# A change to a kernel

A Trainium2 kernel in raw Bass. Each change is traced through the code before it is run; then its result is given, and at the end why.

## The inputs

From the reference program:

~~~python
D_MODEL = 1024
BATCH = 1
SEQ = 256
DEPTH = 1
RW_HEAD_DIM = 64
RW_WIDTH = D_MODEL // 2
RW_HEADS = RW_WIDTH // RW_HEAD_DIM
RW_DECAY_RANK = 64
RW_ICLR_RANK = 64
RW_GATE_RANK = 128
RW_GN_EPS = 64e-5
RET_QK_DIM = 64
RET_QK_WIDTH = D_MODEL // 2
RET_HEADS = RET_QK_WIDTH // RET_QK_DIM
RET_V_DIM = 2 * RET_QK_DIM
RET_V_WIDTH = RET_HEADS * RET_V_DIM
RET_CHUNK = 128
ROPE_BASE = 10000.0
RET_GN_EPS = 1e-5
D_FF = 2816
CONV_WIDTH = 3
RMS_EPS = 1e-6
RW_SIZES = (RW_WIDTH, RW_WIDTH, RW_WIDTH, RW_DECAY_RANK, RW_ICLR_RANK, RW_GATE_RANK)
RET_SIZES = (RET_QK_WIDTH, RET_QK_WIDTH, RET_V_WIDTH, RET_V_WIDTH)
RW_COLS = sum(RW_SIZES)
RET_COLS = sum(RET_SIZES)
IN_SIZES = (RW_COLS, RET_COLS, D_MODEL, D_MODEL)
IN_COLS = sum(IN_SIZES)
D_PLE = 256
D_MIX = 2 * D_MODEL
GM_WIDTH = D_MIX // 2
GM_HEADS = 8
GM_HEAD_DIM = GM_WIDTH // GM_HEADS
GM_CHUNK = 128
SSM_WIDTH = D_MIX - GM_WIDTH
SSM_HEAD_DIM = 64
SSM_HEADS = SSM_WIDTH // SSM_HEAD_DIM
SSM_GROUPS = 2
def setup_inputs(seed=0):
    out = dict(first_inputs(seed))
    for name, value in second_inputs(seed + 1).items():
        if name != "x":
            out[name + "_2"] = value
    return out
def setup_inputs(seed=0):
    import zlib
    import numpy as np
    out = dict(_drawn_inputs(seed))
    spreads = {}
    factors = {'rw_w2': 8.0,
     'rw_lnx_b': 8.0,
     'ffn_conv_b': 6.462,
     'gm_ln_g_2': 5.082,
     'gm_ln_b_2': 35.112,
     'conv_b_2': 5.285,
     'ffn2_norm_2': 2.736,
     'ple_norm_2': 18.365,
     'ple_b_gate_2': 64.0}
    for name, (base, spread) in spreads.items():
        noise = np.random.default_rng([zlib.crc32(name.encode()), seed]).standard_normal(out[name].shape)
        drawn = base * np.exp(spread * noise) if base else spread * noise
        out[name] = jnp.asarray(drawn.astype(out[name].dtype))
    for name, factor in factors.items():
        out[name] = (out[name] * factor).astype(out[name].dtype)
    return out
~~~

## The kernel

This version passes the check below. Parts that the changes do not touch are left out, as marked.

~~~python
from contextlib import ExitStack
import numpy as np
import concourse.bass as bass
from concourse import mybir
F32 = mybir.dt.float32
F32R = mybir.dt.float32r
I32 = mybir.dt.int32
ACT = mybir.ActivationFunctionType
ALU = mybir.AluOpType
AX_X = mybir.AxisListType.X
P = 128
T = 256
D = 1024
KD = D // P
NHALF = T // P
# ... lines 16 to 23 left out
RING = 4
UNIT = 2048
STREAM = (
    ("rw", RW_COLS // 256), ("ret", RET_COLS // 256), ("gates", 2 * D // 256),
    ("branch_rw", 2), ("branch_ret", 4), ("mix_out", 4), ("conv_up", 2 * PAIRS), ("conv_down", PAIRS),
    ("ffn1_up", 2 * PAIRS), ("ffn1_down", PAIRS), ("v", 4), ("u", 4), ("xbc", XBC // 256), ("z", 4),
    ("mix2_out", 8),
    ("ffn2_up", 2 * PAIRS), ("ffn2_down", PAIRS), ("ple_gate", 4), ("ple_proj", 1),
)
FIRST = {}
UNITS = 0
for _name, _n in STREAM:
    FIRST[_name] = UNITS
    UNITS += _n
AGAIN = {
    "dt_adt": ("rw_sq", 1), "dt_cs": ("rw_kk0", 1), "dt_e": ("rw_norm", 1), "dt_ecs": ("rw_normrt", 1),
    "dt_mm": ("rw_rk", 1), "dt_na": ("rw_abkr", 1), "dt_used": ("rw_bonus", 1), "dt_whi": ("rw_gnv", 1),
    "dt_wlo": ("rw_gnrt", 1), "gm_mix": ("rw_yn", 1), "gm_ms": ("rw_yg", 1), "gm_rt": ("rw_yhi", 1),
    "gm_sq": ("rw_init", 1), "gm_v": ("rw_lora", 2), "gm_var": ("rw_css", 2), "gm_wt": ("rw_sums", 2),
    "gm_wtc": ("rw_z", 3), "gm_y": ("rw_e", 3), "gm_ya": ("rw_sw", 4), "ssm_att": ("rw_as", 4),
    "ssm_bmc": ("rw_g", 2), "ssm_cb": ("rw_v", 2), "ssm_diff": ("rw_fd", 14), "ssm_exp": ("rw_tr", 2),
    "ssm_min": ("rw_l", 1), "ssm_ms": ("rw_lt", 2), "ssm_off": ("rw_xa", 1), "ssm_row": ("rw_xac", 2),
    "ssm_rt": ("rw_f", 7), "ssm_sq": ("rw_up", 3), "ssm_state": ("rw_xmv", 1), "ssm_stc": ("rw_w", 2),
# ... lines 47 to 56 stand in the diff
for _step in WEAVE:
    BEFORE[_step] = _n
    _n += WEAVE[_step]
assert _n == 4 * (12 + 8 + 2), _n
WEAVE_2 = {"xs": 4, "bm": 4, "st": 4, "row": 4, "a0": 3, "a1": 3, "a2": 2, "a3": 0, "f0": 4, "f1": 4}
BEFORE_2 = {}
_n = 0
for _step in WEAVE_2:
    BEFORE_2[_step] = _n
    _n += WEAVE_2[_step]
assert _n == 4 * (4 + 4), _n
COLS = (
    ("mix_pre", 8), ("ffn_pre", 8), ("mu", 14), ("w0", 4), ("a0", 4), ("k_k", 4), ("k_a", 4),
    ("r_k", 4), ("lnx_w", 4), ("lnx_b", 4), ("conv1_w", 3 * 44), ("conv1_b", 44), ("ffn1", 8),
    ("mix2", 8), ("gm_b", 8), ("gm_out", 8), ("conv2_w", 4 * 12), ("conv2_b", 12), ("ssm", 8),
    ("ffn2", 8), ("ple", 8),
)
COL = {}
NCOL = 0
for _name, _n in COLS:
    COL[_name] = NCOL
    NCOL += _n
ROWS = ("mix_post", "ffn_post", "gm_ln_g", "gm_ln_b", "ple_b", "final")
# ... lines 80 to 122 left out
def two_layers(nc, io, out):
# ... lines 124 to 141 left out
    with ctx:
        def sb(name, shape, dt=F32, scope=ctx):
            return scope.enter_context(nc.sbuf_tensor(name, shape, dt))
        sems = {}
        def sem(name):
            name = AGAIN.get(name, (name, 0))[0]
# ... lines 148 to 151 left out
        x_hi = sb("x_hi", [P, KD, T], F32R)
        x_lo = sb("x_lo", [P, KD, T], F32R)
# ... lines 154 to 178 left out
        pm = sb("pm", [P, 14, T], F32, ra)
# ... lines 180 to 216 left out
        lt = pm[:, 8:12, :].rearrange("p a (b n) -> p (a b) n", n=CHUNK)
        ys_v = pm[:, 8:12, :].rearrange("p (m a) n -> p m (a n)", m=2)
# ... lines 219 to 300 left out
        S = sem
        kc = io["consts"].rearrange("p (k n) -> p k n", n=P)
        block = ctx.enter_context(nc.Block())
        @block.sync
        def _(sp):
# ... lines 306 to 309 left out
            def load(u, it, nk, src):
                if u >= RING:
                    sp.wait_ge(unit_used, at(u - RING + 1, it, 4))
                dst = w_raw[:, u % RING, :].rearrange("p (k n) -> p k n", k=nk)
                sp.dma_start(dst, src).then_inc(raw_landed[u % RING], 16)
# ... lines 315 to 354 left out
        @block.gpsimd
        def _(pool):
# ... lines 357 to 363 left out
            def rsqrt(dst, src, ready, count, signal):
                pool.wait_ge(S(ready), count)
                pool.tensor_tensor(dst, src, norm_s[:, 12:12 + src.shape[-1]], ALU.pow).then_inc(S(signal), 1)
# ... lines 367 to 441 left out
            rsqrt(gm_s[:, 22:24], gm_s[:, 18:20], "gm_var", AGAIN["gm_var"][1] + 1, "gm_rt")
# ... lines 443 to 447 left out
            rsqrt(gm_s[:, 30:32], gm_s[:, 26:28], "gm_ms", AGAIN["gm_ms"][1] + 1, "gm_rt")
            rsqrt(dt_s[:, 11, 0, 12:16], dt_s[:, 11, 0, 4:8], "ssm_ms", AGAIN["ssm_ms"][1] + 1, "ssm_rt")
# ... lines 450 to 458 left out
        @block.tensor
        def _(pe):
            def mm3_t(dst, w_slot, c0, x_h, x_l, first, last):
                for n, (w, x) in enumerate(((w_hi, x_h), (w_hi, x_l), (w_lo, x_h))):
                    mm = pe.matmul(dst, w[:, w_slot, c0:c0 + P], x, start=(first and n == 0), stop=(last and n == 2))
                return mm
            def unit_t(u, it, nk, x_h, x_l, banks, part=None, ready=None):
                if not part:
                    pe.wait_ge(lo_split, at(u + 1, it, 4))
                tiles = [(c, k) for c in range(UNIT // nk // P) for k in range(nk)]
                for c, k in tiles if part is None else tiles[4 * part:4 * part + 4]:
# ... lines 470 to 473 left out
                if part in (None, 3):
                    mm.then_inc(unit_used, 1)
            def unit_r(u, it, nk, k0, ktotal, x_h, x_l, banks, part=None):
                if not part:
                    pe.wait_ge(lo_split, at(u + 1, it, 4))
                width = UNIT // nk
                tiles = [(k, m) for k in range(nk) for m in range(NHALF)]
                for k, m in tiles if part is None else tiles[part * nk // 2:(part + 1) * nk // 2]:
                    for c in range(width // 512):
                        for n, (x, w) in enumerate(((x_h, w_hi), (x_h, w_lo), (x_l, w_hi))):
                            o = k * width + c * 512
                            mm = pe.matmul(pb[banks[m][c]][:, :], x[:, k0 + k, m * P:(m + 1) * P],
                                           w[:, u % RING, o:o + 512], start=(k0 + k == 0 and n == 0),
                                           stop=(k0 + k == ktotal - 1 and n == 2))
                if part in (None, 3):
                    mm.then_inc(unit_used, 1)
            def fill(step):
                for n in range(BEFORE[step], BEFORE[step] + WEAVE[step]):
                    j, part = divmod(n, 4)
                    u = FIRST["ret"] + j
                    if part == 0:
                        def read(signal, count, unit):
                            assert 4 * (unit + 1) <= BEFORE[step], (step, j)
                            pe.wait_ge(S(signal), count)
                        if j < 12 and j % 2 == 0 and j >= 4:
                            read("ret_free", j // 2 - 1, j - 3)
                        elif 12 <= j < 16:
                            read("ret_free", 5 + (j - 12) // 2, 9 + (j - 12) // 2 * 2)
                        elif 16 <= j < 20:
                            read("gates_ev", j - 15, j - 4)
                        elif j >= 20:
                            pe.wait_ge(S("rw_done"), 1)
                            read("gates_ev", 6 + 2 * (j - 20), 17 + 2 * (j - 20))
                    if j < 12:
                        b = j // 2 % 2
                        unit_r(u, None, 4, 4 * (j % 2), 8, x_hi, x_lo, ((4 + 2 * b,), (5 + 2 * b,)), part)
                    elif j < 20:
                        unit_t(u, None, 8, x_hi, x_lo, (4 + j % 4,), part)
                    else:
                        unit_t(u, None, 4, yrw_hi, yrw_lo, (4 + 2 * (j - 20), 5 + 2 * (j - 20)), part)
            OUT = ((4, 5), (6, 7))
            def rows(name, ktotal, x_h, x_l, banks=OUT, ready=None):
                for j in range(dict(STREAM)[name]):
                    if ready:
                        ready(j)
                    unit_r(FIRST[name] + j, None, 2, 2 * j, ktotal, x_h, x_l, banks)
            def out_rows(name, ktotal, x_h, x_l, ready=None, first=0):
                units = dict(STREAM)[name]
                u = FIRST[name] + units - 2
                for j in range(first, units - 2):
                    if ready:
                        ready(j)
                    unit_r(FIRST[name] + j, None, 2, 2 * j, ktotal, x_h, x_l, OUT)
# ... lines 527 to 539 left out
                        mm.then_inc(S("half_out"), 1)
                mm.then_inc(unit_used, 2)
            def turn_normed(src, signal):
                for b in range(4):
                    for i in range(2):
                        for m in range(NHALF):
                            k = 2 * b + i
                            tr = pe.transpose(pb[b][:, i * T + m * P:i * T + (m + 1) * P],
                                              src[:, m, k * P:(k + 1) * P], ident)
                    tr.then_inc(S(signal), 1)
            def norm(n):
                for m in range(NHALF):
                    pe.wait_ge(S("norm_xn"), 2 * n + m + 1)
                    for k in range(KD):
                        tr = pe.transpose(pb[k // 2][:, k % 2 * T + m * P:k % 2 * T + (m + 1) * P],
                                          xn[:, m, k * P:(k + 1) * P], ident)
                        if m and k % 2:
                            tr.then_inc(S("norm_tr"), 1)
            def normed(n):
                return lambda k: pe.wait_ge(S("norm_lo"), 8 * n + max(k + 1, 2))
            pe.wait_ge(S("consts_landed"), 32)
            norm(0)
            for j in range(7):
# ... lines 563 to 568 stand in the diff
            def low_rank(first_bank, left, right):
                for t in range(4):
                    mm = pe.matmul(pb[first_bank + t // 2][:, t % 2 * T:t % 2 * T + T], left[:, t * P:(t + 1) * P],
                                   right, start=True, stop=True)
                mm.then_inc(S("rw_z"), 1)
            def head_sums(first_bank, src):
                for t in range(4):
                    mm = pe.matmul(pb[first_bank + t // 2][:, t % 2 * T:t % 2 * T + T], consts[:, KIND["heads"], :],
                                   src[:, t, :], start=True, stop=True)
                mm.then_inc(S("rw_sums"), 1)
            low_rank(0, small_w[0:64, 0, :], act_w[0:64, 0, :])
            pe.wait_ge(S("rw_sq"), 1)
            head_sums(2, t2)
            fill("low_rank")
            pe.wait_ge(S("rw_sw"), 4)
            low_rank(0, small_w[64:128, 0, :], pm[64:128, 12, :])
            pe.wait_ge(S("rw_norm"), 1)
            low_rank(2, small_w[:, 1, :], act_w[:, 1, :])
            fill("norms")
            def by_token(src, first_bank):
                for m in range(NHALF):
                    for t in range(4):
                        tr = pe.transpose(pb[first_bank + m][:, t * P:(t + 1) * P], src[:, t, m * P:(m + 1) * P],
# ... lines 592 to 594 left out
            by_token(pm[:, 8:12, :], 2).then_inc(S("rw_tr"), 2)
# ... lines 596 to 598 left out
            fill("keys")
# ... lines 600 to 622 left out
            def block(x):
                return lambda *a: of_block(x, *a)
# ... lines 625 to 631 left out
            fill("l")
            for j in range(LEVELS):
# ... lines 634 to 636 left out
                in_blocks(0, block(lm), block(xi) if j else eye).then_inc(S("rw_t"), 1)
                if j == 0:
                    pe.wait_ge(S("rw_v"), 2)
                    mm = against(2, pm[:, 4:8, :], a_f)
                elif j == 1:
                    pe.wait_ge(S("rw_fd"), 2)
                    mm = by_token(pm[:, 4:8, :], 2)
# ... lines 644 to 647 left out
                elif j == 4:
                    mm = in_blocks(2, block(gm), token(v_rm))
                else:
                    mm = against(2, b_f, pm[:, 0:4, :])
                mm.then_inc(S("rw_f"), 1)
                fill(f"t{j}")
# ... lines 654 to 657 left out
                if j < LEVELS - 1:
                    in_blocks(2, block(xt), block(tp))
                in_blocks(0, block(tp), block(xt)).then_inc(S("rw_x"), 1)
                if j == LEVELS - 1:
                    against(2, pm[:, 4:8, :], pm[:, 0:4, :]).then_inc(S("rw_f"), 1)
                fill(f"x{j}")
# ... lines 664 to 669 left out
            fill("xa")
            pe.wait_ge(S("rw_fd"), 14)
            in_blocks(2, block(xt), block(gm)).then_inc(S("rw_xmv"), 1)
            fill("xmv")
            pe.wait_ge(S("rw_w"), 2)
            pe.wait_ge(S("rw_xac"), 2)
            for c in range(4):
                m, e = divmod(c, 2)
                tok = slice(64 * e, 64 * e + 64)
                if c:
# ... lines 680 to 686 left out
                    fill(f"u{c}")
                    pe.wait_ge(S("rw_u"), c)
                if c < 3:
                    for q, t in HEADS:
                        dst = pb[0][64 * q:64 * q + 64, t * 64:t * 64 + 64]
                        pe.matmul(dst, of_token(b_rm, q, m, t, e), of_block(wv, q, m, t, e), start=True, stop=False)
                        mm = pe.matmul(dst, of_token(k_rm, q, m, t, e), of_token(v_rm, q, m, t, e), start=False,
                                       stop=True)
                    mm.then_inc(S("rw_s"), 1)
                    fill(f"s{c}")
            for q, m, t in BLOCKS:
                for e in range(2):
                    dst = pb[q][64 * e:64 * e + 64, (4 * m + t) * 64:(4 * m + t) * 64 + 64]
                    pe.matmul(dst, of_block(g2, q, m, t, e), of_token(v_rm, q, m, t, e), start=True, stop=False)
                    mm = pe.matmul(dst, of_block(g1, q, m, t, e), of_block(wv, q, m, t, e), start=False, stop=True)
            mm.then_inc(S("rw_yp"), 1)
            for q, t in HEADS:
                f = slice(64 * q, 64 * q + 64)
                for c in range(1, 4):
                    m, e = divmod(c, 2)
                    mm = pe.matmul(pb[2 + q][64 * e:64 * e + 64, (4 * m + t) * 64:(4 * m + t) * 64 + 64],
                                   pm[f, t, c * 64:c * 64 + 64], st[f, c, t, :], start=True, stop=True)
            mm.then_inc(S("rw_yp"), 1)
            fill("y")
            fill("y2")
# ... lines 712 to 718 left out
            fill("yt")
# ... lines 720 to 728 left out
            fill("qk")
# ... lines 730 to 746 left out
            fill("sc0")
            pe.wait_ge(S("ret_rc"), 1)
            for m in range(NHALF):
# ... lines 750 to 752 left out
                for h in range(8):
                    q, t = h % 2, h // 2
                    dst = pb[2 * m + q][:, t * P:(t + 1) * P]
                    mm = pe.matmul(dst, sco[:, q, t, :], vr_rm[:, m, h * P:(h + 1) * P], start=True, stop=not m)
                    if m:
                        mm = pe.matmul(dst, qd_f[64 * q:64 * q + 64, t, :], rstate[64 * q:64 * q + 64, t, :],
# ... lines 759 to 762 left out
                fill(f"o{m}")
            fill("stats")
# ... lines 765 to 772 left out
            fill("rest0")
            fill("rest1")
# ... lines 775 to 778 left out
            out_rows("mix_out", 8, x_hi, x_lo)
            def up_pairs(name, taken_gate, taken_val, n):
                def body(j, it):
                    pe.wait_ge(S(taken_val if j % 2 else taken_gate), at(j // 2 + 1, it, 2))
                    unit_t(FIRST[name] + j, it, 8, x_hi, x_lo, (j % 4,), ready=None if j else normed(n))
# ... lines 784 to 787 left out
            up_pairs("conv_up", "conv_gfree", "conv_vfree", 1)
            out_rows("conv_down", KF, h_hi, h_lo, ready=hidden_ready("conv"))
            norm(2)
            up_pairs("ffn1_up", "ffn1_gfree", "ffn1_hid", 2)
            out_rows("ffn1_down", KF, h_hi, h_lo, ready=hidden_ready("ffn1"))
            norm(3)
            def block(name, b, free):
                if free:
                    pe.wait_ge(S("uvz_free"), free)
                for j in (2 * b, 2 * b + 1):
                    unit_r(FIRST[name] + j, None, 4, 4 * (j % 2), 8, x_hi, x_lo, ((4 + 2 * b,), (5 + 2 * b,)))
            pe.wait_ge(S("norm_lo"), 32)
            block("v", 0, 0)
            block("v", 1, 0)
            pe.wait_ge(S("dt_wlo"), AGAIN["dt_wlo"][1] + 1)
            for m in range(NHALF):
                for k in range(KD):
                    for n, (x, w) in enumerate(((x_hi, w_dt_hi), (x_hi, w_dt_lo), (x_lo, w_dt_hi))):
                        mm = pe.matmul(pb[0][:, 16 * m:16 * m + 16], x[:, k, m * P:(m + 1) * P], w[:, k, :],
                                       start=(k == 0 and n == 0), stop=(k == KD - 1 and n == 2))
            mm.then_inc(S("dt_mm"), 1)
            pe.wait_ge(S("gm_small"), 48)
            for h in range(8):
# ... lines 811 to 824 stand in the diff
                                   vg_rm[:, m, h * P:(h + 1) * P], start=True, stop=True)
                mm.then_inc(S("gm_mix"), 1)
            for j in range(6):
                if j < 4:
                    pe.wait_ge(S("uvz_free"), 3 + j // 2)
                else:
                    pe.wait_ge(S("xbc_taps"), 6 * (j - 3))
                unit_t(FIRST["xbc"] + j, None, 8, x_hi, x_lo, (4 + j % 4,))
            pe.wait_ge(S("gm_y"), AGAIN["gm_y"][1] + 1)
            turn_normed(u_rm, "gm_tr")
            def fill_2(step):
                for n in range(BEFORE_2[step], BEFORE_2[step] + WEAVE_2[step]):
                    j, part = divmod(n, 4)
# ... lines 838 to 845 stand in the diff
                            pe.wait_ge(S("uvz_free"), 6)
                        unit_r(FIRST["mix2_out"] + j - 4, None, 2, 2 * (j - 4), 16, y2_hi, y2_lo, OUT, part)
            fill_2("xs")
            pe.wait_ge(S("gm_lo"), 8)
            pe.wait_ge(S("xbc_silu"), 6)
            for m in range(NHALF):
                for t in range(8):
                    tr = pe.transpose(pb[2 * m + t // 4][:, t % 4 * P:(t % 4 + 1) * P], xbc_f[:, t, m * P:(m + 1) * P],
                                      ident)
                tr.then_inc(S("ssm_tr"), 1)
            fill_2("bm")
            pe.wait_ge(S("ssm_xrm"), 2)
            for g in range(2):
                tr = pe.transpose(pb[0][:, g * P:(g + 1) * P], xbc_f[:, 8 + g, 0:P], ident)
            tr.then_inc(S("ssm_tr"), 1)
            for m in range(NHALF):
                for g in range(2):
                    mm = pe.matmul(pb[1][:, (2 * m + g) * P:(2 * m + g + 1) * P], xbc_f[:, 8 + g, m * P:(m + 1) * P],
                                   xbc_f[:, 10 + g, m * P:(m + 1) * P], start=True, stop=True)
            mm.then_inc(S("ssm_cb"), 1)
            fill_2("st")
            pe.wait_ge(S("ssm_bmc"), AGAIN["ssm_bmc"][1] + 1)
            pe.wait_ge(S("ssm_xds"), AGAIN["ssm_xds"][1] + 1)
# ... lines 869 to 882 left out
            pe.wait_ge(S("ssm_stc"), AGAIN["ssm_stc"][1] + 2)
            for n in range(4):
                m, g = divmod(n, 2)
                if n < 3:
                    pe.wait_ge(S("ssm_diff"), AGAIN["ssm_diff"][1] + 2 * n + 2)
# ... lines 888 to 894 left out
                pe.wait_ge(S("ssm_att"), AGAIN["ssm_att"][1] + n + 1)
# ... lines 896 to 911 left out
            rows("ple_gate", 8, x_hi, x_lo)
# ... lines 913 to 919 left out
        @block.scalar
        def _(act):
# ... lines 922 to 927 left out
            def ahead(u):
                while nxt[0] < min(u + RING, UNITS):
                    split(nxt[0])
                    nxt[0] += 1
            def in_step(name, body):
                def step(j, it):
                    if it is None:
                        ahead(FIRST[name] + j)
# ... lines 936 to 941 left out
                ahead(FIRST[name] - 1)
                in_turns(act, units, step)
            def run_ahead(name, but=0):
                for j in range(dict(STREAM)[name] - but):
                    ahead(FIRST[name] + j)
# ... lines 947 to 966 left out
            def turned_hi(base, turned, banks, name, dst, signal):
                for k in range(8):
                    act.wait_ge(S(turned), base + k // 2 + 1)
                    act.activation(dst[:, k, :], bank(banks[k // 2], 2)[:, k % 2, :], ACT.Copy,
                                   scale=col(name, k)).then_inc(S(signal), 1)
            def norm_split(n, name):
                turned_hi(4 * n, "norm_tr", (0, 1, 2, 3), name, x_hi, "norm_hi")
# ... lines 974 to 978 left out
            ahead(-1)
# ... lines 980 to 986 left out
            ahead(FIRST["ret"] - 1)
            act.wait_ge(S("ret_trig"), 1)
            act.activation(trig[:, 4:6, :, :], trig[:, 2:4, :, :], ACT.Sin).then_inc(S("ret_sin"), 1)
            def block_copy(b, used, dst, func):
                for m in range(NHALF):
                    ins = act.activation(dst[:, m, :], pb[4 + 2 * (b % 2) + m][:, :], func)
                ins.then_inc(S(used), 1)
# ... lines 994 to 996 left out
            def behind(step):
                done = BEFORE[step] // 4
                while evacuated[0] < done:
                    j = evacuated[0]
                    if j >= 12 or j % 2:
                        act.wait_ge(unit_used, FIRST["ret"] + j + 1)
                    if j < 12 and j % 2:
                        block_copy(j // 2, "ret_free", ret_dst[j // 2], ACT.Copy if j < 8 else ACT.Silu)
                    elif 12 <= j < 20:
                        if j == 16:
                            act.wait_ge(S("rw_done"), 1)
                        dst = sig_rw if j < 16 else sig_ret
                        act.activation(dst[:, 2 * (j % 4):2 * (j % 4) + 2, :], bank(4 + j % 4, 2),
                                       ACT.Sigmoid).then_inc(S("gates_ev"), 1)
                    evacuated[0] += 1
                ahead(FIRST["ret"] + done)
            act.wait_ge(S("rw_pm"), 14)
            act.activation(act_w[0:64, 0, :], pm[0:64, 12, :], ACT.Tanh).then_inc(S("rw_lora"), 1)
            act.activation(act_w[:, 1, :], pm[:, 13, :], ACT.Sigmoid).then_inc(S("rw_lora"), 1)
            act.wait_ge(S("rw_kk0"), 1)
            act.activation(t2, t1[:, :, :], ACT.Square).then_inc(S("rw_sq"), 1)
            act.wait_ge(S("rw_z"), 1)
            for t in range(4):
                act.activation(sw[:, t, :], bank(t // 2, 2)[:, t % 2, :], ACT.Sigmoid,
                               bias=col("w0", t)).then_inc(S("rw_sw"), 1)
            act.wait_ge(S("rw_z"), 2)
            for t in range(4):
                act.activation(a_s[:, t, :], bank(t // 2, 2)[:, t % 2, :], ACT.Sigmoid,
                               bias=col("a0", t)).then_inc(S("rw_as"), 1)
            act.wait_ge(S("rw_norm"), 1)
            act.activation(t2, t2, ACT.Sqrt).then_inc(S("rw_normrt"), 1)
            behind("low_rank")
            act.wait_ge(S("rw_z"), 3)
            for b in range(2):
                act.activation(g_t[:, 2 * b:2 * b + 2, :], bank(2 + b, 2), ACT.Copy).then_inc(S("rw_g"), 1)
            act.wait_ge(S("rw_css"), 2)
            act.activation(e_pos[:, :, :], css[:, :, :], ACT.Exp, scale=-DECAY_SCALE).then_inc(S("rw_e"), 1)
            act.wait_ge(S("rw_e"), 1)
            act.activation(css[:, :, :], css[:, :, :], ACT.Exp, scale=DECAY_SCALE).then_inc(S("rw_e"), 1)
            act.activation(b_f[:, :, :], b_f[:, :, :], ACT.Exp, scale=-DECAY_SCALE).then_inc(S("rw_e"), 1)
            act.wait_ge(S("rw_tr"), 2)
            for m in range(NHALF):
                act.activation(v_rm[:, m, :], pb[2 + m][:, :], ACT.Copy).then_inc(S("rw_v"), 1)
            behind("norms")
            behind("keys")
            behind("l")
            behind("t0")
            for j in range(1, LEVELS):
                act.wait_ge(S("rw_t"), j + 1)
                for q in range(2):
                    act.activation(tp[:, 8 * q:8 * q + 8, :], bank(q, 8), ACT.Copy).then_inc(S("rw_tp"), 1)
                behind(f"t{j}")
                behind(f"x{j}")
            act.wait_ge(S("rw_xa"), 1)
            for e in range(2):
                dst = xa[:, :, :].rearrange("p t (m e n) -> p m t e n", m=2, e=2)[:, :, :, e, :]
                act.activation(dst, pb[e][:, :].rearrange("p (m t n) -> p m t n", m=2, t=4),
                               ACT.Copy).then_inc(S("rw_xac"), 1)
            for step in ("xa", "xmv", "s0", "u1", "s1", "u2", "s2", "u3"):
                behind(step)
            act.wait_ge(S("rw_yp"), 1)
            for q in range(2):
                dst = ys_v.rearrange("p m (t q d) -> p m t q d", t=4, q=2)[:, :, :, q, :]
                act.activation(dst, pb[q][:, :].rearrange("p (m t d) -> p m t d", m=2, t=4),
                               ACT.Copy).then_inc(S("rw_y"), 1)
            behind("y")
            act.wait_ge(S("rw_gnv"), 1)
            act.activation(gn[:, 2, :], gn[:, 1, :], ACT.Sqrt).then_inc(S("rw_gnrt"), 1)
            behind("y2")
            for t in range(4):
# ... lines 1067 to 1071 left out
            behind("yt")
# ... lines 1073 to 1075 left out
            behind("qk")
            act.wait_ge(S("ret_r"), 1)
            act.activation(rstate[:, :, :], bank(0, 4), ACT.Copy).then_inc(S("ret_rc"), 1)
            behind("sc0")
            behind("o0")
            behind("o1")
            act.wait_ge(S("ret_var"), 1)
            act.activation(ret_s[:, 9, :], ret_s[:, 8, :], ACT.Sqrt).then_inc(S("ret_rt"), 1)
            behind("stats")
# ... lines 1085 to 1087 left out
            behind("rest0")
            behind("rest1")
            for j in range(4):
                ahead(FIRST["branch_ret"] + j)
                act.wait_ge(S("merged"), j + 1)
                act.activation(x_hi[:, 2 * j:2 * j + 2, :], merged[:, 2 * j:2 * j + 2, :],
# ... lines 1094 to 1107 left out
                    act.wait_ge(S("conv_vfree"), at(j // 2 + 3, it, 2))
                    act.activation(gate[:, b, :].rearrange("p (i n) -> p i n", i=2), cgate[:, b, :, :],
                                   ACT.Gelu_apprx_tanh).then_inc(S("conv_gelu"), 1)
            in_step("conv_up", conv_first_tap)
            run_ahead("conv_down", 2)
            def swiglu_gate(name):
                act.sem_inc(S(name + "_gfree"), 2)
                def body(j, it):
                    if j % 2:
                        return
                    b = j // 2 % 2
                    act.wait_ge(unit_used, at(FIRST[name + "_up"] + j + 1, it, 4))
                    act.wait_ge(S(name + "_hid"), at(j // 2 + 1, it, 2))
                    act.activation(gate[:, b, :], pb[j % 4][:, :], ACT.Silu).then_inc(S(name + "_gfree"), 1)
                in_step(name + "_up", body)
                run_ahead(name + "_down", 2)
            norm(2)
            norm_split(2, "ffn1")
            swiglu_gate("ffn1")
            norm(3)
            norm_split(3, "mix2")
            act.wait_ge(S("dt_small"), 64)
            act.activation(w_dt_hi[:, :, :], w_dt[:, :, :], ACT.Copy).then_inc(S("dt_whi"), 1)
# ... lines 1131 to 1137 stand in the diff
                if j % 2:
                    act.wait_ge(unit_used, FIRST["v"] + j + 1)
                    uvz_copy(j // 2)
                if j == 5:
                    act.wait_ge(S("dt_na"), AGAIN["dt_na"][1] + 1)
                    act.activation(dt_s[:, 2, :, :], dt_s[:, 1, :, :], ACT.Exp).then_inc(S("dt_e"), 1)
                    act.activation(rows16[:, 1, :], rows16[:, 1, :], ACT.Exp).then_inc(S("dt_e"), 1)
            def xbc_first_tap(j, it):
                act.wait_ge(unit_used, FIRST["xbc"] + j + 1)
                for i in range(2):
                    k = 2 * j + i
                    act.activation(xbc_f[:, k, :], bank(4 + j % 4, 2)[:, i, :], ACT.Identity, bias=col("conv2_b", k),
                                   scale=col("conv2_w", 36 + k)).then_inc(S("xbc_tap3"), 1)
                if j in (1, 2):
                    m = j - 1
                    act.wait_ge(S("gm_ya"), AGAIN["gm_ya"][1] + m + 1)
                    act.activation(vg_rm[:, m, :], u_rm[:, m, :], ACT.Square,
                                   accum_out=gm_s[:, 24 + m:25 + m]).then_inc(S("gm_sq"), 1)
            in_step("xbc", xbc_first_tap)
            def behind_2(step):
                done = BEFORE_2[step] // 4
                while z_copied[0] < min(done // 2, 2):
                    act.wait_ge(unit_used, FIRST["z"] + 2 * z_copied[0] + 2)
                    uvz_copy(4 + z_copied[0])
                    z_copied[0] += 1
                ahead(FIRST["z"] + done)
            z_copied = [0]
            ahead(FIRST["z"] - 1)
            turned_hi(0, "gm_tr", (0, 1, 2, 3), "gm_out", y2_hi, "gm_hi")
            for j in range(6):
                act.wait_ge(S("xbc_taps"), 6 * j + 6)
                act.activation(xbc_f[:, 2 * j:2 * j + 2, :], xbc_f[:, 2 * j:2 * j + 2, :],
                               ACT.Silu).then_inc(S("xbc_silu"), 1)
# ... lines 1171 to 1182 left out
            act.wait_ge(S("ssm_state"), AGAIN["ssm_state"][1] + 1)
# ... lines 1184 to 1187 left out
            for n in range(4):
                act.wait_ge(S("ssm_min"), AGAIN["ssm_min"][1] + n + 1)
# ... lines 1190 to 1200 left out
            for u in range(FIRST["mix2_out"] + 4, FIRST["mix2_out"] + 6):
                ahead(u)
# ... lines 1203 to 1214 left out
        @block.vector
        def _(dve):
# ... lines 1217 to 1225 left out
            def ahead(u):
                while nxt[0] < min(u + RING, UNITS):
                    split(nxt[0])
                    nxt[0] += 1
            def in_step(name, body):
                def step(j, it):
                    if it is None:
                        ahead(FIRST[name] + j)
# ... lines 1234 to 1239 left out
                ahead(FIRST[name] - 1)
                in_turns(dve, units, step)
            def run_ahead(name, but=0):
                for j in range(dict(STREAM)[name] - but):
                    ahead(FIRST[name] + j)
# ... lines 1245 to 1252 left out
            def turned_lo(base, hi, banks, name, dst_hi, dst, signal):
                for k in range(8):
                    dve.wait_ge(S(hi), base + k // 2 * 2 + 2)
                    dve.scalar_tensor_tensor(out=dst[:, k, :], in0=bank(banks[k // 2], 2)[:, k % 2, :],
                                             scalar=col(name, k), in1=dst_hi[:, k, :], op0=ALU.mult,
                                             op1=ALU.subtract).then_inc(S(signal), 1)
            def norm(n, name, out):
# ... lines 1260 to 1266 left out
                turned_lo(8 * n, "norm_hi", (0, 1, 2, 3), name, x_hi, x_lo, "norm_lo")
            norm(0, "mix_pre", lambda m: None)
            ahead(-1)
# ... lines 1270 to 1275 left out
            for i, quarter in enumerate((0.0, 0.25)):
# ... lines 1277 to 1281 left out
                for part in (PI_A, PI_B, PI_C):
                    link(dve.scalar_tensor_tensor(out=rest, in0=turns, scalar=-part, in1=src, op0=ALU.mult, op1=ALU.add))
# ... lines 1284 to 1291 left out
            def shift_mix(j, it):
# ... lines 1293 to 1297 left out
                for i in range(2):
                    dve.scalar_tensor_tensor(out=pm[:, 2 * j + i, :], in0=act_w[:, i, :], scalar=col("mu", 2 * j + i),
                                             in1=now[:, i, :], op0=ALU.mult, op1=ALU.add).then_inc(S("rw_pm"), 1)
            in_step("rw", shift_mix)
            ahead(FIRST["ret"] - 1)
            link(dve.tensor_scalar(omka[:, :], col("k_a", 0, 4), -1.0, 1.0, ALU.mult, ALU.add))
            dve.wait_ge(S("rw_pm"), 14)
            for t in range(4):
                ins = dve.tensor_scalar(t1[:, t, :], pm[:, 4 + t, :], col("k_k", t), None, ALU.mult)
# ... lines 1307 to 1309 left out
            def behind(step):
                done = BEFORE[step] // 4
                while 20 + merged_rw[0] < done:
                    j = merged_rw[0]
                    dve.wait_ge(unit_used, FIRST["branch_rw"] + j + 1)
                    dve.wait_ge(S("gates_ev"), 4)
                    for b in range(2):
                        k = 4 * j + 2 * b
                        dve.tensor_tensor(merged[:, k:k + 2, :], bank(4 + 2 * j + b, 2), sig_rw[:, k:k + 2, :],
                                          ALU.mult).then_inc(S("merged_rw"), 1)
                    merged_rw[0] += 1
                ahead(FIRST["ret"] + done)
# ... lines 1322 to 1331 left out
            behind("low_rank")
# ... lines 1333 to 1339 left out
            link(dve.tensor_tensor(pm[:, 4:8, :], pm[:, 4:8, :], t1[:, :, :], ALU.mult))
            for t in range(4):
                ins = dve.scalar_tensor_tensor(out=t1[:, t, :], in0=pm[:, t, :], scalar=col("r_k", t),
                                               in1=pm[:, 4 + t, :], op0=ALU.mult, op1=ALU.mult)
            ins.then_inc(S("rw_rk"), 1)
            behind("norms")
# ... lines 1346 to 1351 left out
            dve.tensor_tensor(pm[:, 4:8, :], pm[:, 4:8, :], css[:, :, :], ALU.mult)
            dve.tensor_tensor(pm[:, 0:4, :], pm[:, 0:4, :], e_pos[:, :, :], ALU.mult).then_inc(S("rw_abkr"), 1)
            dve.wait_ge(S("rw_sums"), 2)
            for b in range(2):
                ins = dve.tensor_tensor(bonus[:, 2 * b:2 * b + 2, :], bank(b, 2), pm[:, 8 + 2 * b:10 + 2 * b, :],
                                        ALU.mult)
            ins.then_inc(S("rw_bonus"), 1)
            behind("keys")
# ... lines 1360 to 1363 left out
            def masked(dst, first_bank, mask, signal):
                for q in range(2):
                    dve.tensor_tensor(dst[:, 8 * q:8 * q + 8, :], bank(first_bank + q, 8), mask,
                                      ALU.mult).then_inc(S(signal), 1)
            def copied(dst, first_bank, signal):
                for i in range(2):
                    dve.tensor_copy(dst[i], pb[first_bank + i][:, :]).then_inc(S(signal), 1)
# ... lines 1371 to 1374 left out
            behind("l")
            for j in range(LEVELS):
# ... lines 1377 to 1388 left out
                else:
                    dst = (k_rm, a_rm, b_rm)[j - 1]
                    copied([dst[:, i, :] for i in range(2)], 2, "rw_fd")
                behind(f"t{j}")
# ... lines 1393 to 1405 left out
                behind(f"x{j}")
            behind("xa")
# ... lines 1408 to 1410 left out
            behind("xmv")
            dve.wait_ge(S("rw_w"), 2)
            for c in range(4):
                m, e = divmod(c, 2)
                tok = slice(64 * e, 64 * e + 64)
                if c:
# ... lines 1417 to 1422 left out
                    behind(f"u{c}")
                if c < 3:
# ... lines 1425 to 1432 left out
                    behind(f"s{c}")
# ... lines 1434 to 1453 left out
            behind("y")
# ... lines 1455 to 1457 left out
            behind("y2")
# ... lines 1459 to 1463 left out
            behind("yt")
# ... lines 1465 to 1467 left out
            behind("qk")
# ... lines 1469 to 1472 left out
            for m in range(NHALF):
# ... lines 1474 to 1478 left out
                behind(("sc0", "o0")[m])
            stats = ret_s[:, 0:6, :].rearrange("p a b -> p (a b)").rearrange("p (h s) -> p h s", s=6)
# ... lines 1481 to 1483 left out
            for m in range(NHALF):
                dve.wait_ge(S("ret_o"), m + 1)
                for h in range(8):
                    ins = dve.bn_stats(stats[:, 8 * m + h, :], o_of(m, h))
            link(ins)
            for n in range(16):
                ins = dve.bn_aggr(mv[:, n, :], stats[:, n, :])
            link(ins)
            dve.tensor_scalar(ret_s[:, 8, :], mv[:, :, 1], 1e-5, None, ALU.add).then_inc(S("ret_var"), 1)
            behind("o1")
# ... lines 1494 to 1504 left out
            behind("stats")
# ... lines 1506 to 1511 left out
            behind("rest0")
            behind("rest1")
# ... lines 1514 to 1518 left out
            for j in range(4):
                ahead(FIRST["branch_ret"] + j)
# ... lines 1521 to 1528 left out
                dve.tensor_tensor(x_lo[:, k, :], merged[:, k, :], x_hi[:, k, :], ALU.subtract).then_inc(S("merged_lo"), 1)
# ... lines 1530 to 1602 left out
            dve.wait_ge(S("dt_whi"), AGAIN["dt_whi"][1] + 1)
            dve.tensor_tensor(w_dt_lo[:, :, :], w_dt[:, :, :], w_dt_hi[:, :, :], ALU.subtract).then_inc(S("dt_wlo"), 1)
            for j in range(4):
                ahead(FIRST["v"] + j)
            dve.wait_ge(S("uvz_free"), 2)
# ... lines 1608 to 1614 left out
            dve.wait_ge(S("dt_mm"), AGAIN["dt_mm"][1] + 1)
# ... lines 1616 to 1619 left out
            dve.wait_ge(S("gm_rt"), AGAIN["gm_rt"][1] + 1)
            for m in range(NHALF):
                dve.tensor_scalar(vg_rm[:, m, :], vg_rm[:, m, :], gm_s[:, 2 * m:2 * m + 1], gm_s[:, 22 + m:23 + m],
                                  ALU.subtract, ALU.mult).then_inc(S("gm_vn"), 1)
            tri4 = consts[:, KIND["tri"]:KIND["tri"] + 1, :].to_broadcast([P, 4, P])
            dve.wait_ge(S("gm_wt"), AGAIN["gm_wt"][1] + 1)
            for b in range(2):
                dve.tensor_tensor(ws_t[:, 4 * b:4 * b + 4, :], bank(1 + b, 4), tri4, ALU.mult).then_inc(S("gm_wtc"), 1)
            ahead(FIRST["u"])
            ahead(FIRST["u"] + 1)
            dve.wait_ge(S("dt_e"), AGAIN["dt_e"][1] + 2)
            e, s_, z_, acc = (dt_s[:, k, :, :] for k in (2, 3, 4, 5))
            link(dve.tensor_scalar(s_, e, 2.0, None, ALU.add))
            link(dve.reciprocal(z_, s_))
            link(dve.tensor_tensor(s_, e, z_, ALU.mult))
            link(dve.tensor_tensor(z_, s_, s_, ALU.mult))
            link(dve.tensor_scalar(acc, z_, 2.0 / 17, 2.0 / 15, ALU.mult, ALU.add))
            for k in (13, 11, 9, 7, 5, 3, 1):
                link(dve.tensor_tensor(acc, acc, z_, ALU.mult))
                link(dve.tensor_scalar(acc, acc, 2.0 / k, None, ALU.add))
            link(dve.tensor_tensor(acc, acc, s_, ALU.mult))
            link(dve.scalar_tensor_tensor(out=acc, in0=dt_s[:, 0, :, :], scalar=0.0, in1=acc, op0=ALU.max, op1=ALU.add))
            dve.scalar_tensor_tensor(out=dt_s[:, 6, :, :], in0=acc, scalar=-1.0,
# ... lines 1643 to 1648 stand in the diff
            dve.wait_ge(S("dt_csd"), 1)
            dve.tensor_tensor(dt_s[:, 8, :, :], pb[3][:, 32:64].rearrange("p (m h) -> p m h", m=2), dt_s[:, 7, :, :],
                              ALU.subtract).then_inc(S("dt_csd"), 1)
# ... lines 1652 to 1658 stand in the diff
                for h in range(8):
                    u = u_rm[:, m, h * P:(h + 1) * P]
                    ins = dve.scalar_tensor_tensor(out=u, in0=pb[2 * m + h // 4][:, h % 4 * P:(h % 4 + 1) * P],
                                                   scalar=col("gm_b", h), in1=u, op0=ALU.add, op1=ALU.mult)
                ins.then_inc(S("gm_ya"), 1)
            def gating_norm():
                dve.wait_ge(S("gm_sq"), AGAIN["gm_sq"][1] + 2)
                dve.tensor_scalar(gm_s[:, 26:28], gm_s[:, 24:26], 1.0 / D, RMS_EPS, ALU.mult,
                                  ALU.add).then_inc(S("gm_ms"), 1)
                dve.wait_ge(S("gm_rt"), AGAIN["gm_rt"][1] + 2)
                for m in range(NHALF):
                    ins = dve.tensor_scalar(u_rm[:, m, :], u_rm[:, m, :], gm_s[:, 30 + m:31 + m], None, ALU.mult)
                ins.then_inc(S("gm_y"), 1)
            def xbc_taps(j, it):
                if j < 2:
                    gated(j)
                for i in range(2):
                    k = 2 * j + i
                    dve.wait_ge(S("xbc_tap3"), 2 * j + 2)
                    for back in (1, 2, 3):
                        n = 6 * j + 3 * i + back
                        if back > 1:
                            dve.wait_ge(S("xbc_taps"), n - 1)
                        dve.scalar_tensor_tensor(out=xbc_f[:, k, back:T], in0=bank(4 + j % 4, 2)[:, i, 0:T - back],
                                                 scalar=col("conv2_w", 12 * (3 - back) + k), in1=xbc_f[:, k, back:T],
                                                 op0=ALU.mult, op1=ALU.add).then_inc(S("xbc_taps"), 1)
                if j == 3:
                    gating_norm()
            in_step("xbc", xbc_taps)
            ahead(FIRST["z"] - 1)
            turned_lo(0, "gm_hi", (0, 1, 2, 3), "gm_out", y2_hi, y2_lo, "gm_lo")
            def behind_2(step):
                ahead(FIRST["z"] + BEFORE_2[step] // 4)
# ... lines 1692 to 1698 left out
            dve.wait_ge(S("dt_ecs"), AGAIN["dt_ecs"][1] + 1)
# ... lines 1700 to 1704 left out
            dve.wait_ge(S("ssm_cb"), AGAIN["ssm_cb"][1] + 1)
# ... lines 1706 to 1709 left out
            def decays(n):
                m, g = divmod(n, 2)
                a = att[n % 2]
                dve.wait_ge(S("ssm_row"), AGAIN["ssm_row"][1] + n + 1)
# ... lines 1714 to 1720 left out
                dve.wait_ge(S("ssm_diff"), AGAIN["ssm_diff"][1] + 2 * n + 2)
# ... lines 1722 to 1724 left out
            dve.wait_ge(S("ssm_state"), AGAIN["ssm_state"][1] + 1)
# ... lines 1726 to 1729 left out
            for n in range(4):
                m, g = divmod(n, 2)
                dve.wait_ge(S("ssm_exp"), AGAIN["ssm_exp"][1] + n + 1)
# ... lines 1733 to 1740 left out
                if m:
                    link(ins)
                    dve.wait_ge(S("ssm_off"), AGAIN["ssm_off"][1] + g + 1)
# ... lines 1744 to 1749 left out
            dve.wait_ge(S("uvz_free"), 6)
# ... lines 1751 to 1754 left out
            dve.wait_ge(S("ssm_sq"), AGAIN["ssm_sq"][1] + 4)
            dve.tensor_scalar(dt_s[:, 11, 0, 4:8], dt_s[:, 11, 0, 0:4], 1.0 / 512, RMS_EPS, ALU.mult,
                              ALU.add).then_inc(S("ssm_ms"), 1)
            dve.wait_ge(S("ssm_rt"), AGAIN["ssm_rt"][1] + 1)
# ... lines 1759 to 1763 left out
            for u in range(FIRST["mix2_out"] + 4, FIRST["mix2_out"] + 6):
                ahead(u)
# ... lines 1766 to 1834 left out
~~~

## The check

Each version is built for the chip and then run in the instruction-level simulator with its race detector on. The run must end, and the outputs must be finite and agree with the reference within bounds. A version can fail by a data race, a semaphore race, a deadlock, NaN or inf, wrong values, a read of memory that it has not written, or a refusal by the build. The simulator fills memory that was never written with NaN and refuses most reads of bytes that still belong to an earlier tile. The race detector takes semaphore waits and drains, with what follows from them, as order. Queue order serves between TensorE's matmuls and transposes, except in the row-tile case below; on another engine it does not order a compute instruction's write after an earlier compute instruction's read, whatever the distance. It also counts as data races, when nothing orders them, two engines on one PSUM bank and 32-partition quadrant, reads included; two matmuls from different row tiles of one tiling mode into one bank and quadrant; and two Pool instructions in which different Q7 cores both read or both write the same 16 partitions, the cores being counted from each operand's start partition. A wait on an engine's compute instruction covers its earlier compute instructions. Most reads of SBUF or PSUM bytes last written under another tensor's name are refused, padding included.

## Change 1, to the kernel above

~~~diff
--- before.py
+++ after.py
@@ -47,10 +47,10 @@
     "ssm_xds": ("rw_yt", 2),
 }
 WEAVE = {
-    "low_rank": 4, "norms": 5, "keys": 8, "l": 2,
+    "pm": 6, "low_rank": 5, "norms": 8, "keys": 6, "l": 2,
     "t0": 1, "t1": 1, "x1": 1, "t2": 1, "x2": 1, "t3": 1, "x3": 1, "t4": 1, "x4": 1, "t5": 1, "x5": 1,
     "xa": 1, "xmv": 1, "s0": 1, "u1": 1, "s1": 1, "u2": 1, "s2": 1, "u3": 1,
-    "y": 8, "y2": 8, "yt": 8, "qk": 4, "sc0": 3, "o0": 3, "o1": 4, "stats": 4, "rest0": 4, "rest1": 4,
+    "y": 6, "y2": 6, "yt": 4, "qk": 4, "sc0": 3, "o0": 3, "o1": 4, "stats": 4, "rest0": 4, "rest1": 4,
 }
 BEFORE = {}
 _n = 0
@@ -563,6 +563,7 @@
                 if j >= 4:
                     pe.wait_ge(S("rw_cp"), j - 3)
                 unit_t(FIRST["rw"] + j, None, 8, x_hi, x_lo, (j % 4,), ready=None if j else normed(0))
+            fill("pm")
             pe.wait_ge(S("rw_small"), 64)
             pe.wait_ge(S("rw_lora"), 2)
             pe.wait_ge(S("rw_pm"), 14)
@@ -811,14 +812,15 @@
                 tr = pe.transpose(pb[1 + h // 4][:, h % 4 * P:(h % 4 + 1) * P], ws_raw[:, h, :], ident)
             tr.then_inc(S("gm_wt"), 1)
             block("u", 0, 1)
+            block("u", 1, 2)
             pe.wait_ge(S("dt_adt"), AGAIN["dt_adt"][1] + 1)
             pe.matmul(pb[3][:, 0:32], consts[:, KIND["tri"], :], dt_s[:, 6, :, :], start=True, stop=True)
             pe.matmul(pb[3][:, 32:64], consts[:, KIND["tri"], P - 1:P].to_broadcast([P, P]), dt_s[:, 6, :, :],
                       start=True, stop=True).then_inc(S("dt_cs"), 1)
-            block("u", 1, 2)
             pe.wait_ge(S("gm_wtc"), AGAIN["gm_wtc"][1] + 2)
-            pe.wait_ge(S("dt_used"), AGAIN["dt_used"][1] + 1)
-            for m in range(NHALF):
+            for m in range(NHALF):
+                if m:
+                    pe.wait_ge(S("dt_used"), AGAIN["dt_used"][1] + 1)
                 pe.wait_ge(S("gm_v"), AGAIN["gm_v"][1] + m + 1)
                 for h in range(8):
                     mm = pe.matmul(pb[2 * m + h // 4][:, h % 4 * P:(h % 4 + 1) * P], ws_t[:, h, :],
@@ -838,8 +840,8 @@
                     if j < 4:
                         b = j // 2
                         if part == 0 and j % 2 == 0:
-                            pe.wait_ge(S("xbc_taps"), 36 if b == 0 else 24)
-                        unit_r(FIRST["z"] + j, None, 4, 4 * (j % 2), 8, x_hi, x_lo, ((4 + 2 * b,), (5 + 2 * b,)), part)
+                            pe.wait_ge(S("xbc_taps"), 36 if b else 24)
+                        unit_r(FIRST["z"] + j, None, 4, 4 * (j % 2), 8, x_hi, x_lo, ((6 - 2 * b,), (7 - 2 * b,)), part)
                     else:
                         if part == 0 and j == 4:
                             assert BEFORE_2[step] == 16
@@ -1131,7 +1133,7 @@
             blocks = ((vg_rm, 0), (vg_rm, 1), (u_rm, 0), (u_rm, 1), (z_s, 0), (z_s, 1))
             def uvz_copy(b):
                 dst, c = blocks[b]
-                block_copy(b, "uvz_free", dst[:, :, c * 512:(c + 1) * 512], ACT.Gelu if b < 4 else ACT.Silu)
+                block_copy(b if b < 4 else b + 1, "uvz_free", dst[:, :, c * 512:(c + 1) * 512], ACT.Gelu if b < 4 else ACT.Silu)
             ahead(FIRST["v"] - 1)
             for j in range(8):
                 ahead(FIRST["v"] + j)
@@ -1643,6 +1645,7 @@
                                      in1=rows16[:, 1:2, :].to_broadcast([P, NHALF, 16]),
                                      op0=ALU.mult, op1=ALU.mult).then_inc(S("dt_adt"), 1)
             ahead(FIRST["u"] + 2)
+            ahead(FIRST["u"] + 3)
             dve.wait_ge(S("dt_cs"), AGAIN["dt_cs"][1] + 1)
             cs_p = pb[3][:, 0:32].rearrange("p (m h) -> p m h", m=2)
             dve.tensor_copy(dt_s[:, 7, :, :], cs_p).then_inc(S("dt_csd"), 1)
@@ -1652,7 +1655,6 @@
             dve.wait_ge(S("dt_csd"), 2)
             dve.sem_inc(S("dt_csd"), 1)
             dve.sem_inc(S("dt_used"), 1)
-            ahead(FIRST["u"] + 3)
             def gated(m):
                 dve.wait_ge(S("gm_mix"), AGAIN["gm_mix"][1] + m + 1)
                 dve.wait_ge(S("uvz_free"), 4)
~~~

### Trace

1. Hunks in order.
 - `WEAVE`: adds `"pm": 6`, sets low_rank 5, norms 8, keys 6, y 6, y2 6, yt 4. This shifts `BEFORE` for `fill` (PE) and `behind` (ACT, DVE), and so banks 4-7, `ret_free`, `gates_ev` and `unit_used`.
 - PE: `fill("pm")` after the seven rw units.
 - PE: `block("u", 1, 2)` moves above the `dt_adt` wait; the `dt_used` wait moves into the m=1 trip.
 - `fill_2`: z block 0 goes to banks 6,7 with taps 24, block 1 to banks 4,5 with taps 36.
 - ACT `uvz_copy`: bank index `b + 1` for z.
 - DVE: `ahead(FIRST["u"] + 3)` moves up before the `dt_cs` wait.

2. The count assert. New front: 6+5+8+6+2 = 27; t0 to x5 gives 11; xa to u3 gives 8; the tail is 6+6+4+4+3+3+4+4+4+4 = 42. The sum is 88 = 4*22, so the assert holds. New `BEFORE`: pm 0, low_rank 6, norms 11, keys 19, l 25, t0 27, t3 32, s0 40, y 46, y2 52, yt 58, qk 62; from qk on it equals the old one.

3. Do the asserts in `read` hold, `4 * (unit + 1) <= BEFORE[step]`? j=4 (n=16) falls in norms: unit 1, 8 <= 11. j=6 (n=24) in keys: 16 <= 19. j=8 (n=32) in t3: 24 <= 32. j=10 (n=40) in s0: 32 <= 40. j=12 (n=48) in y: 40 <= 46. j=14 (n=56) in y2: 48 <= 52. j=16 (n=64) in qk: 52 <= 62. No assert fires while building.

4. `fill("pm")`: n=0..5, that is unit ret+0 whole and ret+1 parts 0,1, into banks 4 and 5. The rw units write banks `(j % 4,)`, 0 to 3, so no bank is shared. The operands x_hi and x_lo were waited for by `normed(0)` in the first rw unit. The splits: both engines run `ahead(FIRST["ret"] - 1)`, which covers units below ret+3, before they need anything that PE issues after pm. This place closes.

5. `fill("low_rank")`: n=6..10. Unit ret+1 ends at n=7 and unit ret+2 starts at n=8; ret+2 is already within the early splits. Closed.

6. `fill("norms")`: n=11..18. Unit ret+2 part 3, unit ret+3 (n=12..15), then unit ret+4 parts 0,1,2 (n=16,17,18). Units ret+3 and ret+4 are split by `behind("low_rank")`: done = 6//4 = 1, so `ahead(FIRST["ret"] + 1)` reaches below ret+5. The slot of ret+4 was held by ret+0, finished in pm. The splits do not block.
 At n=16, j=4 and part 0, so `read("ret_free", j // 2 - 1, j - 3)` issues `pe.wait_ge(S("ret_free"), 1)`. The question is who raises it, and whether that engine gets there while PE stands inside norms.

7. `ret_free` is raised by ACT in `block_copy(j // 2, "ret_free", ...)`, which runs in `behind` for odd j below `done`. The first is j=1, needing done >= 2.
 `behind("low_rank")`: done = 1; only j=0 is passed, and it copies nothing. `behind("norms")`: done = 11//4 = 2, so the first copy is here.
 Between those two calls the ACT lines are printed whole: `act.wait_ge(S("rw_z"), 3)`, the g_t copies, the `rw_css` wait, the Exp lines, then `act.wait_ge(S("rw_tr"), 2)`, the v_rm copies, and only then `behind("norms")`.

8. Who raises `rw_tr`? PE, in `by_token(pm[:, 8:12, :], 2).then_inc(S("rw_tr"), 2)`, which is written after `fill("norms")`. Could an unseen line raise it sooner? `AGAIN` has `"ssm_exp": ("rw_tr", 2)`, so the first use totals exactly 2, and this one increment accounts for all of it. Could `ret_free` start above zero? Unit j=14 waits for 6, which equals the six blocks of `ret_dst`, so the count has no offset.
 PE at n=16 therefore waits for ret_free 1; ACT waits for rw_tr 2 ahead of the copy; rw_tr comes from PE after n=18. PE runs its stream in program order, so the transposes cannot pass the wait. The cycle is complete.

9. The old counts as a check: norms was n=4..8, units 1 and 2 only. n=16 fell in keys, after the rw_tr transposes; ACT's `behind("keys")` with done = 9//4 = 2 made the copy. The cycle did not exist there. The assert in `read` compares only unit numbers with `BEFORE`, so it does not see the rw_tr wait.

10. Second layer, `block("u", 1, 2)` moved up: banks 6,7 wait for uvz_free 2. Units u+2 and u+3 are covered by DVE's `ahead(FIRST["u"] + 1)`, which comes before it raises dt_adt. `ahead(u+3)` then needs unit u+2 used, which PE now finishes without dt_cs. No cycle is visible.

11. `dt_used` only for m=1: m=0 writes banks 0 and 1, m=1 banks 2 and 3. The dt sums sit in bank 3, so only m=1 needs that wait. Bank 1's transposes were read before `gm_wtc`, which is still waited for. Bank 0's dt_mm result feeds dt_adt through DVE, already waited for. Closed.

12. z banks: block 0 on 6,7 follows xbc j=2,3, whose taps end at 24; block 1 on 4,5 follows j=4,5, whose taps end at 36. ACT: b=4 gives index 5, bank 4+2*1 = 6; b=5 gives index 6, bank 4. This matches PE. `uvz_free` 6 still guards mix2_out.

13. Ranking: the only fault found is the PE and ACT cycle of steps 6 to 8. It is certain on every schedule, and lies in the first layer before any output. The forecast is a deadlock, with PE on `ret_free` inside `fill("norms")` and ACT on `rw_tr`.

Verdict before the run: it deadlocks (chance of passing: 3 in 100).

### Result

The version deadlocked.

~~~text
DeadlockException: Deadlock detected!
simulate(): machine quiescent with 21 timeline(s) still parked — deadlock:
  core 0 I-1467: parked on SemWait { wait: SyncWait { sync_type: semaphore, id: 122, ant_name: Some("ret_free"), wait_mode: sem_ge_imm, wait_value: Some(1), wait_reg: None }, receive_overhead_ns: 12 }
  core 0 I-572: parked on SemWait { wait: SyncWait { sync_type: semaphore, id: 117, ant_name: Some("rw_lt"), wait_mode: sem_ge_imm, wait_value: Some(2), wait_reg: None }, receive_overhead_ns: 35 }
  core 0 I-6716: parked on SemWait { wait: SyncWait { sync_type: semaphore, id: 162, ant_name: Some("rw_tr"), wait_mode: sem_ge_imm, wait_value: Some(2), wait_reg: None }, receive_overhead_ns: 8 }
  core 0 I-7799: parked on SemWait { wait: SyncWait { sync_type: semaphore, id: 104, ant_name: Some("hi_split"), wait_mode: sem_ge_imm, wait_value: Some(13), wait_reg: None }, receive_overhead_ns: 7 }
[cut]
~~~

## Trying a fix

Steps 6 to 8 found it: the parked `ret_free` 1 is PE's wait at n=16 inside `fill("norms")`, and `rw_tr` 2 is ACT's wait ahead of `behind("norms")`. The raised low_rank and norms counts set it off; `BEFORE["keys"]` must not exceed 16.

~~~diff
--- before.py
+++ after.py
@@ -48,5 +48,5 @@
 }
 WEAVE = {
-    "pm": 6, "low_rank": 5, "norms": 8, "keys": 6, "l": 2,
+    "pm": 6, "low_rank": 5, "norms": 5, "keys": 8, "l": 3,
     "t0": 1, "t1": 1, "x1": 1, "t2": 1, "x2": 1, "t3": 1, "x3": 1, "t4": 1, "x4": 1, "t5": 1, "x5": 1,
     "xa": 1, "xmv": 1, "s0": 1, "u1": 1, "s1": 1, "u2": 1, "s2": 1, "u3": 1,
~~~

The front still sums to 27, so the total stays 88. Norms ends at n=15; n=16 falls in keys, after the `rw_tr` transposes, and `behind("norms")` still copies unit 1. Keys needs only units 4 and 5, within that call's splits. At n=24, in l, `behind("keys")` supplies `ret_free` 2. The remaining risk is an unseen wait before a split, or the earlier `sig_rw` copy in `behind("y2")`; neither appears likely to fail. Chance of passing: 80 in 100.

The patched version passed the check.

The run confirms that the new counts end the deadlock and that nothing else fails the check; the patched version was not run on a chip. The patch cures the fault, keeping pm and giving up three of the change's parts in norms. Two corrections: "The raised low_rank and norms counts" alone give 5+8 = 13, so the parts in pm are needed too, and the raise of low_rank is not needed, since 6+4+8 = 18 also exceeds 16; "must not exceed 16" holds only while ACT's first copy comes after its `rw_tr` wait, as it does in `behind("norms")` here, since a pm of 8 or more would put that copy in `behind("low_rank")`.

## Why change 1 failed

Each engine issues its waits in program order, so a wait may stand in a step only if the engine that raises the count gets there without something that the waiting engine issues later. The rule comes from the code. A chip would hang as well (not run there): the Trainium skill's hang guide names an unsatisfiable set of semaphore waits as a usual cause.

In the original kernel n=16 lay in `keys`, after the transposes.

The trace in hindsight. The forecast was right, by the real cause. Steps 6 to 8 decided it, and the recount and the message bear them out. Steps 10 to 12 named no second fault. The patched version keeps those moves in `block("u", 1, 2)`, the `dt_used` wait and the z banks, so its pass supports closing them in the simulator, though no run tested any of them alone.

To carry over. When work units are redistributed over the steps of an interleaved schedule, check for each wait that moved into an earlier step, or whose increment moved into a later one, that the engine raising it reaches the increment without first waiting on something the waiting engine issues after that wait. A builder assert on unit counts does not test this.
